# A change to a kernel

A Trainium2 kernel in raw Bass. Each change is traced through the code before it is run; then its result is given, and at the end why.

## The inputs

From the reference program:

~~~python
D_MODEL = 1024
BATCH = 1
SEQ = 512
DEPTH = 1
DEC_BATCH = 8
DEC_SEQ = 8
PAST_LEN = 512
PAGE_SIZE = 128
NSA_HEADS = 8
NSA_KV_HEADS = 2
NSA_GROUP = NSA_HEADS // NSA_KV_HEADS
HEAD_DIM = 64
CMP_LEN = 32
CMP_STRIDE = 16
CMP_HIDDEN = 4 * HEAD_DIM
SEL_BLOCK = 64
SEL_TOP = 16
WINDOW = 512
WIN_Q_BLOCK = 128
SEL_Q_BLOCK = 64
DN_HEADS = 8
DN_HEAD_DIM = 64
CONV_W = 4
DN_CHUNK = 64
NUM_BUCKETS = 32
MAX_DISTANCE = 128
N_GROUPS = 4
EXPERTS_PER_GROUP = 8
N_EXPERTS = N_GROUPS * EXPERTS_PER_GROUP
TOP_K_IN_GROUP = 2
D_EXPERT = D_MODEL // 4
EPS = 1e-6
NEG_INF = -1e30
F32 = jnp.float32
NSA_Q_DIM = NSA_HEADS * HEAD_DIM
NSA_KV_DIM = NSA_KV_HEADS * HEAD_DIM
DN_DIM = DN_HEADS * DN_HEAD_DIM
DN_CONV_DIM = 3 * DN_DIM
MIX_WIDTH = NSA_Q_DIM + DN_DIM
IN_SPLITS = (NSA_Q_DIM, NSA_KV_DIM, NSA_KV_DIM, NSA_KV_DIM, NSA_KV_DIM, NSA_KV_DIM, NSA_KV_DIM,
             3 * NSA_HEADS, DN_CONV_DIM, DN_HEADS, DN_HEADS, DN_DIM)
IN_DIM = sum(IN_SPLITS)
~~~

The reference program's inputs, by name, type and shape:

~~~text
x_prompt: float32 [1, 512, 1024]
x_sample: float32 [8, 8, 1024]
cache_cmp_k: float32 [1, 40, 128, 2, 64]
cache_cmp_v: float32 [1, 40, 128, 2, 64]
cache_sel_k: float32 [1, 40, 128, 2, 64]
cache_sel_v: float32 [1, 40, 128, 2, 64]
cache_win_k: float32 [1, 8, 512, 2, 64]
cache_win_v: float32 [1, 8, 512, 2, 64]
state_delta: float32 [1, 8, 8, 64, 64]
state_conv: float32 [1, 8, 3, 1536]
page_table: int32 [8, 4]
c_prompt: float32 [1, 1024]
c_sample: float32 [8, 1024]
rel_bias: float32 [32, 8]
w_ada: float32 [1, 1024, 6144]
b_ada: float32 [1, 6144]
norm_mix_g: float32 [1, 1024]
norm_ffn_g: float32 [1, 1024]
w_in: float32 [1, 1024, 3368]
cmp_pos_k: float32 [1, 32, 64]
cmp_w1_k: float32 [1, 2048, 256]
cmp_w2_k: float32 [1, 256, 64]
cmp_pos_v: float32 [1, 32, 64]
cmp_w1_v: float32 [1, 2048, 256]
cmp_w2_v: float32 [1, 256, 64]
conv_w: float32 [1, 4, 1536]
dn_a_log: float32 [1, 8]
dn_dt_bias: float32 [1, 8]
dn_norm_g: float32 [1, 64]
w_out: float32 [1, 1024, 1024]
router_group_w: float32 [1, 1024, 4]
router_group_b: float32 [1, 4]
router_expert_w: float32 [1, 1024, 32]
router_expert_b: float32 [1, 32]
expert_w_gate: float32 [1, 32, 1024, 256]
expert_w_up: float32 [1, 32, 1024, 256]
expert_w_down: float32 [1, 32, 256, 1024]
final_norm_g: float32 [1024]
~~~

## The kernel

This version passes the check below. Parts that the changes do not touch are left out, as marked.

~~~python
from contextlib import ExitStack
import math
import numpy as np
import concourse.bass as bass
from concourse import mybir
F32 = mybir.dt.float32
I32 = mybir.dt.int32
ALU = mybir.AluOpType
ACT = mybir.ActivationFunctionType
AX = mybir.AxisListType.X
P = 128
D = 1024
KD = D // P
SEQ = 512
NB = 8
TS = 8
NTOK = SEQ + NB * TS
TILES = 5
PT = SEQ // P
# ... lines 20 to 33 left out
BUCKETS = 32
# ... lines 35 to 57 left out
def bucket_edges():
    half = BUCKETS // 2
# ... lines 60 to 70 left out
        self.eng, self.sem, self.n = eng, sem, 0
# ... lines 72 to 83 left out
def stage_front(nc, m, sb, sem, t, outs):
    PS = m.PS
# ... lines 86 to 91 left out
    x_in, sq, rt, rc, dg_ok, xT_ps, hT_a, hT_v = [sem(f"x_in{i}") for i in range(TILES)], sem("sq"), sem("rt"), sem("rc"), sem("dg_ok"), sem("xT_ps"), sem("hT_a"), sem("hT_v")
# ... lines 93 to 100 left out
    HALF = NTOK // 2
# ... lines 102 to 113 left out
    before = lambda n, e: sum(o == e for o in own[:n + 1])
# ... lines 115 to 122 left out
    with ExitStack() as ctx:
# ... lines 124 to 156 left out
        def evacuate(eng, n, copy, done):
# ... lines 158 to 160 left out
            if chan:
                if g == QG:
                    copy(m.qT[:, i, :].rearrange("p (b n) -> p b n", b=2), PS[:, b:b + 2, 0:HALF]).then_inc(done, 1)
                else:
# ... lines 165 to 167 left out
                    copy(m.xc[:, ch, CW - 1 + SEQ:].rearrange("p (b j) -> p b j", j=TS + CW - 1)[:, :, CW - 1:],
                         PS[:, b + 1, SEQ - HALF:HALF].rearrange("p (b j) -> p b j", j=TS)).then_inc(done, 1)
# ... lines 170 to 246 left out
        def _(pool):
# ... lines 248 to 294 left out
            rows = m.rb_dram.ap().rearrange("v h w -> v (h w)")
            pool.dma_start(m.rb_rep.ap()[0:P, :], rows[0].partition_broadcast(P)).then_inc(rb_out, 16)
            pool.dma_start(m.rb_rep.ap()[P:P + TS, :], rows[1].partition_broadcast(TS)).then_inc(rb_out, 16)
# ... lines 298 to 302 left out
        def _(act):
# ... lines 304 to 312 left out
            def root_mean(i):
                r = ROWS[i]
                act.wait_ge(x_in[i], 16)
                nc.scalar.activation(junk[0:r, :], xt(i)[0:r], ACT.Square, accum_out=ssq[0:r, 0, i:i + 1]).then_inc(sq, 1)
                act.wait_ge(sq, i + 1)
                nc.scalar.activation(ssq[0:r, 1, i:i + 1], ssq[0:r, 0, i:i + 1], ACT.Sqrt, scale=1.0 / D, bias=m.eps[0:r, 0:1]).then_inc(rt, 1)
# ... lines 319 to 327 left out
            for c in range(2):
# ... lines 329 to 333 left out
                for k in range(c * KC, (c + 1) * KC, 2):
                    nc.scalar.activation(hT[:, k, 0:SEQ], hT[:, k, 0:SEQ], ACT.Identity, scale=modT[:, 1, k, 0:1], bias=modT[:, 0, k, 0:1]).then_inc(hT_a, 1)
# ... lines 336 to 345 left out
        def _(dve):
# ... lines 347 to 350 left out
            def scaled_identity(i):
                r = ROWS[i]
                dve.wait_ge(rt, i + 1)
                V.reciprocal(ssq[0:r, 2, i:i + 1], ssq[0:r, 1, i:i + 1]).then_inc(rc, 1)
                dve.wait_ge(rc, i + 1)
                V.tensor_scalar(diag[0:r, i, 0:r], m.ident[0:r, 0:r], ssq[0:r, 2, i:i + 1], None, ALU.mult).then_inc(dg_ok, 1)
# ... lines 357 to 368 left out
            def prompt(k):
                V.tensor_scalar(hT[:, k, 0:SEQ], hT[:, k, 0:SEQ], modT[:, 1, k, 0:1], modT[:, 0, k, 0:1], ALU.mult, ALU.add).then_inc(hT_v, 1)
            for c in range(2):
# ... lines 372 to 376 left out
                V.tensor_tensor(modT[:, :, ks, :], PS[:, 7, c * P:c * P + 2 * KC * NSEQ].rearrange("p (w k s) -> p w k s", w=2, s=NSEQ),
                                vecT[:, 0:2 * KD].rearrange("p (w k) -> p w k", w=2)[:, :, ks].unsqueeze(3).to_broadcast([P, 2, KC, NSEQ]), ALU.add).then_inc(modT_ok, 1)
                dve.wait_ge(modT_ok, 2 * c + 1)
                V.scalar_tensor_tensor(out=modT[:, 1, ks], in0=modT[:, 1, ks], scalar=1.0, in1=vecT[:, 2 * KD:][:, ks].unsqueeze(2).to_broadcast([P, KC, NSEQ]),
                                       op0=ALU.add, op1=ALU.mult).then_inc(modT_ok, 1)
# ... lines 382 to 390 left out
                V.tensor_tensor(by_b, by_b, of(0), ALU.add).then_inc(hT_v, 1)
# ... lines 392 to 413 left out
            for n, (g, i) in enumerate(units):
# ... lines 415 to 419 left out
                if n == ROWS_AFTER:
                    dve.wait_ge(bb_in, 96)
                    dve.wait_ge(b_ps, KD)
                    for j in range(4):
                        V.tensor_tensor(rowsB[strip(j)], PS[strip(j), 6:8, :], rowsB[strip(j)], ALU.add).then_inc(b_ok, 1)
                    dve.wait_ge(b_ok, 4)
                    for j in range(2):
                        V.scalar_tensor_tensor(out=rowsB[strip(j), 1, :], in0=rowsB[strip(j), 1, :], scalar=1.0, in1=gain2[strip(j), :],
                                               op0=ALU.add, op1=ALU.mult).then_inc(b_ok, 1)
        @block.tensor
        def _(pe):
# ... lines 431 to 475 left out
            for i in range(TILES):
                turn(i)
                if i == 0:
                    pe.wait_ge(v_in, 32)
                    nc.tensor.transpose(PS[:, 6, 256:256 + 3 * KD], vecs, m.ident[96:96 + 3 * KD, 96:96 + 3 * KD]).then_inc(v_ps, 1)
# ... lines 481 to 539 left out
NPAD = TILES * P
# ... lines 541 to 551 left out
def keep_busy(nc, bank, lhs, rhs, count):
    for _ in range(count):
        nc.tensor.matmul(bank, lhs, rhs, start=True, stop=True)
# ... lines 555 to 567 left out
def stage_middle(nc, m, sb, sem, t, outs):
    PS = m.PS
# ... lines 570 to 591 left out
    with ExitStack() as ctx:
# ... lines 593 to 595 left out
        sq = tb("sq", [P, 2, NPAD])
# ... lines 597 to 643 left out
        def _(pool):
# ... lines 645 to 649 left out
            for e in range(2):
                rows = slice(e * HD, (e + 1) * HD)
# ... lines 652 to 659 left out
            nc.gpsimd.memset(m.yT[:, :, NTOK:NPAD], 0.0).then_inc(tail_ok, 1)
# ... lines 661 to 688 left out
        def _(act):
            def first_tap(c):
                if c >= 2:
                    act.wait_ge(silu_ok, 2 * (c - 1))
                nc.scalar.activation(acc[:, c % 2, 0:N], m.xc[:, c, 0:N], ACT.Copy, scale=m.convwT[:, c, 0:1]).then_inc(tap_ok, 1)
            def channel(c):
# ... lines 695 to 698 left out
                if c < QK:
# ... lines 700 to 704 left out
                    nc.scalar.activation(sq[:, c % 2, :], m.yT[:, c, :], ACT.Square).then_inc(sq_ok, 1)
# ... lines 706 to 949 left out
def stage_delta(nc, m, sb, sem, t, outs):
    PS = m.PS
# ... lines 952 to 957 left out
    ws_ps, v_ok, sk_ps, so_ps, s_ok, o_ok, zero_ok = [sem("d_" + x) for x in ("ws_ps", "v_ok", "sk_ps", "so_ps", "s_ok", "o_ok", "zero_ok")]
# ... lines 959 to 963 left out
    C = HD
# ... lines 965 to 981 left out
    half = [slice(0, C), slice(C, P)]
    with ExitStack() as ctx:
# ... lines 984 to 1019 left out
        def _(sp):
# ... lines 1021 to 1024 left out
            sp.dma_start(m.h2_dram.ap()[NTOK:NTOK + NT, :], zero[0:NT]).then_inc(zeroed, 16)
            sp.wait_ge(s_ok, C2)
            for e in range(2):
                sp.dma_start(outs[8][0, 0].rearrange("(m e) k v -> e k m v", e=2)[e], S[half[e], :, e]).then_inc(sto, 16)
            sp.wait_ge(ss_ok, M4)
            for mm in range(M4):
                for e in range(2):
                    sp.dma_start(outs[16][0].rearrange("b (m e) k v -> e m k b v", e=2)[e, mm], Sn[half[e], mm]).then_inc(m.state_out, 16)
# ... lines 1033 to 1035 left out
        def _(pool):
            G_ = nc.gpsimd
            link = Chain(pool, pchain)
            def spreads(i):
                v = VAR[i]
                pool.wait_ge(a_ps, i)
                G_.tensor_tensor(r4(gsp), em(g[:, i, :]), over(m.upincC[:, v, :]), ALU.mult).then_inc(sp_ok, 1)
                G_.tensor_tensor(r4(bsp), em(beta[:, i, :]), over(m.identC[:, :]), ALU.mult).then_inc(sp_ok, 1)
                if i >= 2:
                    pool.wait_ge(qk_ok, i - 1)
                G_.tensor_tensor(r4(dm[:, i % 2, :]), em(cum[:, 0, i, :]), over(m.upnegC[:, v, :]), ALU.subtract).then_inc(cn_ok, 1)
                pool.wait_ge(b_ps, i)
                G_.tensor_copy(r3(gbc), bc(g[:, i, :])).then_inc(sp_ok, 1)
            def scaled(i):
# ... lines 1050 to 1052 left out
                G_.tensor_tensor(v3, v3, bc(beta[:, i, :]), ALU.mult).then_inc(kv_ok, 1)
# ... lines 1054 to 1068 left out
            G_.memset(zero, 0.0).then_inc(zero_in, 1)
# ... lines 1070 to 1078 left out
            G_.memset(wm[:, :, :], 0.0).then_inc(zero_ok, 1)
# ... lines 1080 to 1085 left out
            for mm in range(M4):
                for e in range(2):
                    if mm or e:
                        pool.wait_ge(sn_ok, 2 * mm + e)
                    G_.tensor_tensor(Sn[half[e], mm], Ss[half[e], :, mm], egls[half[e], :, 2 * mm + e].unsqueeze(2).to_broadcast([HD, NB, HD]), ALU.mult).then_inc(sn_ok, 1)
        @block.scalar
        def _(act):
# ... lines 1093 to 1115 left out
            def take_out(n):
                i, c = n // 2, n % 2
                act.wait_ge(so_ps, n + 1)
                nc.scalar.copy(o(i)[half[c], :], PS[half[1 - c], 6, :]).then_inc(o_ok, 1)
            def square(i):
                if i:
                    act.wait_ge(o_ss, i)
                act.wait_ge(o_ok, min(2 * i + 2, C2 + 1))
                nc.scalar.activation(osq, o(i), ACT.Square).then_inc(o_sq, 1)
            def root(i):
                act.wait_ge(o_ss, i + 1)
                nc.scalar.activation(oss[:, i, 1, :], oss[:, i, 0, :], ACT.Sqrt, scale=1.0 / HD, bias=m.eps[:, 0:1]).then_inc(o_rt, 1)
# ... lines 1128 to 1180 left out
            for b in range(NB // 2, NB):
                nc.scalar.activation(vm[:, b, :], vf[0:R, :], ACT.Copy, scale=m.bmask[0:R, b:b + 1]).then_inc(vm_a, 1)
# ... lines 1183 to 1185 left out
            nc.scalar.copy(o(PT)[0:R, :].rearrange("p (m e v) -> p e m v", e=2, v=HD), PS[0:R, 6:8, 0:HW].rearrange("p e (m v) -> p e m v", v=HD)).then_inc(o_ok, 1)
# ... lines 1187 to 1191 left out
        def _(dve):
# ... lines 1193 to 1244 left out
            def new_values(n):
# ... lines 1246 to 1250 left out
                V.tensor_tensor(vf[half[c], :], U[half[c], i % 2, :], PS[half[c], 7, :], ALU.subtract).then_inc(v_ok, 1)
# ... lines 1252 to 1334 left out
            for mm in range(M4):
                dve.wait_ge(sn_ok, 2 * mm + 2)
                dve.wait_ge(su_ps, mm + 1)
                V.tensor_tensor(Sn[:, mm], Sn[:, mm], PS[:, mm, :].rearrange("p (b v) -> p b v", v=HD), ALU.add).then_inc(ss_ok, 1)
# ... lines 1339 to 1341 left out
        def _(pe):
# ... lines 1343 to 1446 left out
            def from_state(n):
# ... lines 1448 to 1455 left out
                if n >= 2:
                    pe.wait_ge(o_ok, n - 1)
# ... lines 1458 to 1461 left out
            def to_state(n):
                i, c = n // 2, n % 2
                pe.wait_ge(v_ok, n + 1)
                for mm in range(M4):
                    for e in range(2):
                        last = MM(PS[half[e], 7, mm * HD:(mm + 1) * HD], kg[half[c], i, head(e, mm)], vf[half[c], head(e, mm)], start=True, stop=True)
                last.then_inc(sk_ps, 1)
                for e, mm, _ in blocks[::2]:
                    last = MM(PS[half[1 - c], 6, head(e, mm)], qk[half[c], i, blk(e, mm)], vf[half[c], head(e, mm)],
# ... lines 1471 to 1528 left out
            for mm in range(M4):
                for b in range(NB):
                    for e in range(2):
                        last = MM(PS[0:R, 4 + e, mm * HD:(mm + 1) * HD], wm[half[e], mm, b * R:(b + 1) * R], Ss[half[e], b, mm, :], start=(b == 0), stop=(b == NB - 1))
            last.then_inc(ws_ps, 1)
            pe.wait_ge(qg_ok, PT + 1)
            pe.wait_ge(o_ok, C2)
            pe.wait_ge(s_ok, C2)
            for mm in range(M4):
                for b in range(NB):
                    for e in range(2):
                        last = MM(PS[0:R, 6 + e, mm * HD:(mm + 1) * HD], qgm[half[e], mm, b * R:(b + 1) * R], Ss[half[e], b, mm, :],
# ... lines 1541 to 1549 left out
            keep_busy(nc, PS[:, 5, :], m.ident[:, :], m.yT[:, 0, 0:512], 2)
            pe.wait_ge(vm_v, 1)
            pe.wait_ge(vm_a, NB // 2)
            for mm in range(M4):
                for e in range(2):
                    last = MM(PS[half[e], mm, :], kg[0:R, PT, head(e, mm)], vm[:, :, head(e, mm)], start=True, stop=True)
                last.then_inc(su_ps, 1)
            turn_out(3)
            keep_busy(nc, PS[:, 5, :], m.ident[:, :], m.yT[:, 0, 0:512], 2)
            turn_out(PT)
            keep_busy(nc, PS[:, 6, :], m.ident[:, :], m.yT[:, 0, 0:512], 2)
def stage_attention(nc, m, sb, sem, t, outs):
    PS = m.PS
# ... lines 1563 to 1566 left out
    o_ps, o_ok, chain, pchain = [sem("a_" + x) for x in ("o_ps", "o_ok", "chain", "pchain")]
# ... lines 1568 to 1606 left out
    with ExitStack() as ctx:
# ... lines 1608 to 1619 left out
        rows = [slice(0, HD), slice(HD, P)]
# ... lines 1621 to 1661 left out
        def _(pool):
            G_ = nc.gpsimd
            link = Chain(pool, pchain)
            link(G_.memset(Qs[:, :, :], 0.0))
            for v in range(KV):
                q = Qs[rows[v], :, v * G * TS:(v + 1) * G * TS].rearrange("p b (g t) -> p b g t", g=G)
                src = m.qT[rows[v], :, SEQ:].rearrange("p g (b t) -> p b g t", t=TS)
                for b in range(NB):
                    last = G_.tensor_copy(q[:, b], src[:, b])
                link(last) if v == 0 else last.then_inc(qs_ok, 1)
            pool.wait_ge(qs_ok, 1)
            for u in range(NU):
# ... lines 1674 to 1681 left out
                link(G_.tensor_tensor(gr[:, x, 0:n], gr[:, x, 0:n], of, ALU.mult))
                by = gr[:, x, 0:1].to_broadcast([P, w]) if kind == "s" else gr[:, x, 0:n].unsqueeze(2).to_broadcast([P, n, w])
                G_.tensor_tensor(prob(u), prob(u), by, ALU.mult).then_inc(n_ok, 1)
        @block.scalar
        def _(act):
            gates = Chain(act, sg)
            gates(nc.scalar.activation(gate[:, :, :], m.z[:, :, Z_GL:Z_GL + 24], ACT.Exp, scale=-1.0))
            def soften(u):
# ... lines 1690 to 1692 left out
                if kind == "p":
                    for v in range(KV):
                        row = prob(u)[:, v]
                        last = nc.scalar.activation(row, row, ACT.Exp, scale=-1.0, bias=mx[:, x, v:v + 1], accum_out=l[:, x, v:v + 1])
                elif kind == "c":
                    last = nc.scalar.activation(prob(u), prob(u), ACT.Exp, scale=-1.0)
                else:
                    last = nc.scalar.activation(prob(u), prob(u), ACT.Exp, scale=-1.0, bias=mx[:, x, 0:1], accum_out=l[:, x, 0:1])
# ... lines 1701 to 1720 left out
            def take_outputs(u):
# ... lines 1722 to 1724 left out
                for e in range(2):
                    last = nc.scalar.copy(m.mixT[rows[e], 0:4, SEQ + 2 * a * TS:SEQ + 2 * (a + 1) * TS].rearrange("p m (r t) -> p r m t", r=2),
                                          PS[rows[e], 4 + n % 2, 0:P].rearrange("p (r m e t) -> p e r m t", r=2, e=2, t=TS)[:, e])
# ... lines 1728 to 1740 left out
        def _(dve):
# ... lines 1742 to 1793 left out
            def share(u):
# ... lines 1795 to 1798 left out
                if kind == "c":
                    link(V.tensor_reduce(l[:, x, :], prob(u), AX, ALU.add))
                V.reciprocal(gr[:, x, 0:n], l[:, x, 0:n]).then_inc(gr_ok, 1)
            def outputs(u):
# ... lines 1803 to 1805 left out
                if kind == "p":
                    for v in range(KV):
                        for e in range(2):
                            last = V.tensor_copy(m.mixT[rows[e], 2 * v:2 * v + 2, a * P:(a + 1) * P], b[rows[v]].rearrange("p (c e n) -> p e c n", e=2, n=P)[:, e])
# ... lines 1810 to 1816 left out
                last.then_inc(o_ok, 1)
            take_keys(0)
            dve.wait_ge(sg, 1)
            V.tensor_scalar(gate[:, :, :], gate[:, :, :], 1.0, None, ALU.add).then_inc(sg, 1)
# ... lines 1821 to 1835 left out
        def _(pe):
# ... lines 1837 to 1840 left out
            def keys(s):
                for piece in key_pieces(s):
# ... lines 1843 to 1850 left out
                    if kind == "kn":
                        last = nc.tensor.transpose(bank[:, 0:NB * TS], m.z[0:NB * TS, PT, zc:zc + P], m.ident[0:NB * TS, 0:NB * TS])
                    else:
                        for j in range(4):
                            src = m.z[:, j, zc:zc + P] if kind == "kp" else m.pages[:, (SEL_K, WIN_K)[br - 1], (2 * units[u][2] + r) * PAGES + j, :]
                            last = nc.tensor.transpose(bank[:, j * P:(j + 1) * P], src, m.ident[:, :])
                    last.then_inc(pt_ps, 1)
            def scores(u):
# ... lines 1859 to 1862 left out
                if kind == "p":
                    if a == 0 and g == 0:
                        pe.wait_ge(pt_v if br == SEL else pt_a, 1)
                    for v in range(KV):
                        last = MM(PS[:, b0 + v, 0:w], m.qT[rows[v], g, a * P:(a + 1) * P], KTp[rows[v], br - 1, 0:w], start=True, stop=True)
                elif kind == "c":
                    for h in range(G):
                        for v in range(KV):
                            last = MM(PS[:, b0 + v, h * NCMP:(h + 1) * NCMP], m.qT[rows[v], h, a * P:(a + 1) * P], m.kcT[rows[v], 0:NCMP], start=True, stop=True)
                else:
                    if br == CMP and a == 0:
                        pe.wait_ge(qs_ok, 1)
                    for r in range(2):
                        b = 2 * a + r
                        if br == CMP:
                            last = MM(PS[rows[r], b0, 0:NCMP], Qs[:, b, :], m.kcT[:, (1 + b) * NCMP:(2 + b) * NCMP], start=True, stop=True)
                        else:
                            if r == 0:
                                pe.wait_ge(pt_v, taken(at(("ks", u, 1))))
                            MM(PS[rows[r], b0, :], Qs[:, b, :], KTs[:, key_units.index(u) % KRING, r, :], start=True, stop=True)
                    if br != CMP:
                        for r in range(2):
                            b = 2 * a + r
                            last = MM(PS[rows[r], b0 + 1, 0:TS], Qs[:, b, :], KTn[:, br - 1, b * TS:(b + 1) * TS], start=True, stop=True)
                last.then_inc(s_ps, 1)
            def turn(u):
                kind, br, a, g = units[u]
                pe.wait_ge(n_ok, u + 1)
                for piece in turn_pieces(u):
# ... lines 1892 to 1894 left out
                    if kind == "p":
                        for j in range(2 * x, min(2 * x + 2, a + 1)):
                            for v in range(KV):
                                q = 2 * (j - 2 * x) + v
                                last = nc.tensor.transpose(bank[:, q * P:(q + 1) * P], prob(u)[:, v, j * P:(j + 1) * P], m.ident[:, :])
                    elif kind == "c":
                        for h in range(G):
                            last = nc.tensor.transpose(bank[0:NCMP, h * P:(h + 1) * P], prob(u)[:, x * G + h, :], m.ident[:, :])
                    elif br == CMP:
                        last = nc.tensor.transpose(bank[0:NCMP, 0:P], prob(u), m.ident[:, :])
                    elif x == 0:
                        for j in range(4):
                            last = nc.tensor.transpose(bank[:, j * P:(j + 1) * P], prob(u)[:, j * P:(j + 1) * P], m.ident[:, :])
                    else:
                        last = nc.tensor.transpose(bank[0:TS, 0:P], prob(u)[:, PAST:LS], m.ident[:, :])
                    last.then_inc(pt_ps, 1)
            def values(u):
                kind, br, a, g = units[u]
                pe.wait_ge(pt_a, taken(last_of(u)))
                if first(u) and out_of(u) >= 2:
                    pe.wait_ge(o_ok, out_of(u) - 1)
                bank = PS[:, 6 + out_of(u) % 2, :]
                if kind == "p":
                    x = 384 if br == SEL else 640
                    for j in range(a + 1):
                        for v in range(KV):
                            last = MM(bank[rows[v], g * P:(g + 1) * P], m.z[:, j, x + v * HD:x + (v + 1) * HD], pT(u)[:, (KV * j + v) * P:(KV * j + v + 1) * P],
                                      start=(br == SEL and g == 0 and j == 0), stop=(br == WIN and j == a), skip_group_check=True)
                elif kind == "c":
                    for v in range(KV):
                        last = MM(bank[rows[v], :], vc(0)[:, v * HD:(v + 1) * HD], pT(u)[0:NCMP, v * 4 * P:(v + 1) * 4 * P], start=False, stop=False, skip_group_check=True)
                else:
# ... lines 1927 to 1930 left out
                    for j in range(1 if br == CMP else 5):
                        for r in range(2):
# ... lines 1933 to 1935 left out
                            last = MM(bank[rows[r], 0:P], pT(u)[0:kw, j * P + r * 64:j * P + (r + 1) * 64], val,
                                      start=(br == CMP), stop=(br == WIN and j == 4), skip_group_check=True)
                last.then_inc(o_ps, 1)
            def finish(u):
                n = at(("o", u, 0))
                free(n)
                pe.wait_ge(o_ok, out_of(u) + 1)
                nc.tensor.transpose(PS[:, 4 + n % 2, 0:P], oS[:, :, :].rearrange("p u d -> p (u d)"), m.ident[:, :]).then_inc(pt_ps, 1)
            for s in range(STEPS):
                keys(s)
                if s == 0:
                    keep_busy(nc, PS[:, 7, :], m.ident[:, :], m.qT[:, 0, 0:512], 2)
# ... lines 1948 to 1956 left out
TOPK = 2
NOV = TOPK * NTOK // (T + 1)
NT = NE + NOV
RING = 6
KOV = -(-NTOK // T) - 1
# ... lines 1962 to 1967 left out
LAST_ROW = TOPK * NTOK + NT - 1
# ... lines 1969 to 1975 left out
def load_w_out(sp, m, t):
    for half in range(2):
        cols = slice(half * 512, (half + 1) * 512)
        sp.dma_start(w_out_parts(m)[:, :, cols], t["w_out"][0].rearrange("(c p) n -> p c n", p=P)[:, :, cols]).then_inc(m.wo_in[half], 16)
def stage_moe(nc, m, sb, sem, t, outs):
    PS = m.PS
    XR = 3
    x_in = [sem(f"r_x_in{i}") for i in range(TILES)]
    mod_in, mods_in, rw_in, rw_ok, split_ok, h_out = sem("r_mod_in"), sem("r_mods_in"), sem("r_rw_in"), sem("r_rw_ok"), sem("r_split_ok"), sem("r_h_out")
    y_ps, x2_ok, sq_ok, rt_ok, h_ok, hT_ps, hT_ok, lg_ps = [sem("r_" + x) for x in ("y_ps", "x2_ok", "sq_ok", "rt_ok", "h_ok", "hT_ps", "hT_ok", "lg_ps")]
    chain, pch, exp_in, exp_ok, cnt_ok, cnt_ps, rank_ps = [sem("r_" + x) for x in ("chain", "pch", "exp_in", "exp_ok", "cnt_ok", "cnt_ps", "rank_ps")]
    lg_ok, ovf_ok, base_ps, put_ok, ids_ps, ids_ok, te_ok, choice_ok = [sem("r_" + x) for x in ("lg_ok", "ovf_ok", "base_ps", "put_ok", "ids_ps", "ids_ok", "te_ok", "choice_ok")]
    gu_in, wd_in = [sem(f"gu_in{s}") for s in range(RING)], [sem(f"wd_in{s}") for s in range(RING)]
# ... lines 1989 to 1995 stand in the diff
    with ExitStack() as ctx:
        def tb(name, shape, dt=F32):
            return ctx.enter_context(nc.sbuf_tensor(name, shape, dt))
        wo = w_out_parts(m)
        modr = tb("mod_r", [P, SLOT])
        mod = modr[:, :].rearrange("p (v k n) -> p v k n", v=2, k=3)
# ... lines 2002 to 2005 left out
        at_slot = m.aux[:, 0:TOPK * TILES * T].rearrange("p (x s) -> p x s", s=T)
        at_tile = tmp_late[:, 0:TOPK * TILES * NT].rearrange("p (x j) -> p x j", j=NT)
        bige = tmp_late[0:1, D:D + NOV * NE].rearrange("p (o e) -> p o e", e=NE)
        diag = m.aux[:, 0:TOPK * TILES * P].rearrange("p (c i n) -> p c i n", c=TOPK, n=P)
# ... lines 2010 to 2012 left out
        mod_f = end[:, 0:2 * D].rearrange("p (v k n) -> p v k n", v=2, k=1)
        fg, junk = end[:, 2 * D:3 * D], end[:, 5 * D:6 * D]
        moved = end[:, 3 * D:5 * D].rearrange("p (s n) -> p s n", s=2)
        rows = [a[:, 0:TILES * D].rearrange("p (i n) -> p i n", n=D) for a in (m.ring[:, 2], modr[:, :])]
# ... lines 2017 to 2019 left out
        he = spare[:, 0:HALF].rearrange("p (s c n) -> p s c n", s=2, c=DC)
        sg = spare[:, HALF:D].rearrange("p (s n) -> p s n", s=2)
# ... lines 2022 to 2027 left out
        it = tb("it", [P, T], I32)
        iot, iof, far = tb("iot", [P, T]), tb("iof", [P, NT]), tb("far", [T, NT])
        val = tb("val", [P, TOPK, TILES])
        put, puti = tb("put", [P, 2, TOPK, TILES]), tb("puti", [P, TOPK, TILES], I32)
        to, fro, ids = tb("to", [T, NT]), tb("fro", [T, NT]), tb("ids", [T, 2, NT], I32)
# ... lines 2033 to 2043 left out
        be = tb("be", [P, 2, NE])
# ... lines 2045 to 2048 left out
        def _(sp):
# ... lines 2050 to 2074 left out
            for i in range(PT):
                sp.dma_start(m.x2[:, i, :], t["x_prompt"][0, i * P:(i + 1) * P, :]).then_inc(x_in[i], 16)
            sp.dma_start(m.x2[0:NB * TS, PT, :], t["x_sample"].rearrange("b j d -> (b j) d")).then_inc(x_in[PT], 16)
# ... lines 2078 to 2094 left out
                    load_gate_up(n)
                if n > RING:
                    sp.wait_ge(dn_ps, n - RING)
                    load_down(n - 1)
            sp.wait_ge(dn_ps, NT - RING + 1)
            spread_rows(sp, m, mod_f, 5, 1, f_in)
# ... lines 2101 to 2107 stand in the diff
            for i in range(TILES):
                sp.wait_ge(o_ok, i + 1)
                to_out = outs[0][0, i * P:(i + 1) * P, :] if i < PT else outs[1].rearrange("b j d -> (b j) d")
                sp.dma_start(to_out, m.x2[0:ROWS[i], i, :]).then_inc(out_done, 16)
            sp.wait_ge(out_done, 16 * TILES)
        @block.gpsimd
        def _(pool):
            G_ = nc.gpsimd
            link = Chain(pool, pch)
            def ints(dst, n, step, base, parts=0):
                rows = slice(0, dst.shape[0])
                link(G_.iota(it[rows, 0:n], pattern=[[step, n]], base=base, channel_multiplier=parts))
                link(G_.tensor_copy(dst, it[rows, 0:n]))
# ... lines 2121 to 2129 left out
            ints(far[:, :], NT, 1, TOPK * NTOK + 1, FAR)
            for c in range(TOPK):
                ints(val[:, c, :], TILES, P, c * NTOK + 1, 1)
            pool.wait_ge(rw_in, 16 * 4)
            link(G_.tensor_copy(rw[:, :, 0:NG], rwg.rearrange("p (k n) -> p k n", k=KD)))
            G_.tensor_copy(rw[:, :, NG:], rwe.rearrange("p (k n) -> p k n", k=KD)).then_inc(rw_ok, 1)
            def gather(n):
# ... lines 2137 to 2139 left out
                pool.indirect_dma_start(xr[:, n % XR, :], None, m.h2_dram.ap(), bass.IndirectOffsetOnAxis(ap=ids[:, 0, j:j + 1], axis=0),
                                        bounds_check=NTOK + NT - 1, oob_is_err=False).then_inc(r_in[n % XR], 16)
            def scatter(n):
                pool.wait_ge(yr_ok, n + 1)
                j = tile_of(n)
                pool.indirect_dma_start(m.ys_dram.ap(), bass.IndirectOffsetOnAxis(ap=ids[:, 1, j:j + 1], axis=0), yr[:, n % 2, :], None,
                                        bounds_check=LAST_ROW, oob_is_err=False).then_inc(y_out[n % 2], 16)
            pool.wait_ge(h_out, 16 * TILES)
            pool.wait_ge(ids_ok, 1)
            for n in range(NT + XR + 1):
                if n < NT:
# ... lines 2151 to 2156 stand in the diff
            def y(i):
                r, b = ROWS[i], 2 * (i % 2)
                if i >= 2:
                    pe.wait_ge(x2_ok, i - 1)
                if i < PT:
                    for half in range(2):
                        if i == 0:
                            pe.wait_ge(m.wo_in[half], 16)
                        for c in range(8):
                            last = MM(PS[0:r, b + half, :], m.mixT[:, c, i * P:i * P + r], wo[:, c, half * HALF:(half + 1) * HALF], start=(c == 0), stop=(c == 7))
                else:
                    for c in range(8):
                        for half, side in enumerate((R, Q)):
                            last = MM(PS[side, b, :], m.mixT[:, c, i * P:i * P + r], wo[:, c, half * HALF:(half + 1) * HALF], start=(c == 0), stop=(c == 7))
                last.then_inc(y_ps, 1)
            def turn_rows(j):
# ... lines 2173 to 2176 left out
                for k in range(KD):
                    last = nc.tensor.transpose(PS[:, 4 + k // 4, (k % 4) * P:(k % 4) * P + r], h2[0:r, j, k * P:(k + 1) * P], m.ident[0:r, 0:r])
# ... lines 2179 to 2189 left out
            def counts():
# ... lines 2191 to 2204 left out
                for x in range(TOPK * TILES):
                    r = ROWS[x % TILES]
                    last = MM(PS[R, 4, 0:NT], at_slot[0:r, x, :], at_tile[0:r, x, :], start=(x == 0), stop=(x == TOPK * TILES - 1))
                last.then_inc(ids_ps, 1)
            def turn(n):
# ... lines 2210 to 2212 left out
                for c in range(KD):
                    last = nc.tensor.transpose(PS[:, n % 2, c * T:(c + 1) * T], xr[:, n % XR, c * P:(c + 1) * P], m.ident[R, R])
# ... lines 2215 to 2235 left out
            def hidden_turn(n):
# ... lines 2237 to 2239 left out
                for c in range(DC):
                    last = nc.tensor.transpose(PS[:, 4 + n % 2, c * T:(c + 1) * T], he[Q, n % 2, c, :], m.ident[Q, Q])
                last.then_inc(h_ps, 1)
            def down_products(n):
# ... lines 2244 to 2252 left out
                def products():
                    for c in range(DC):
                        s = dict(start=(c == 0), stop=(c == DC - 1))
                        MM(PS[R, b, :], heT[:, n % 2, c, :], wd[:, c, 0:HALF], **s)
                        last = MM(PS[Q, b, :], heT[:, n % 2, c, :], wd[:, c, HALF:], **s)
# ... lines 2258 to 2279 left out
                if n:
                    hidden_turn(n - 1)
                if n + 1 < NT:
                    turn(n + 1)
                if n:
                    down_products(n - 1)
# ... lines 2286 to 2297 stand in the diff
        @block.scalar
        def _(act):
            act.dma_start(rwg, t["router_group_w"][0].rearrange("(p k) n -> p (k n)", k=KD)).then_inc(rw_in, 16)
            act.dma_start(rwe, t["router_expert_w"][0].rearrange("(p k) n -> p (k n)", k=KD)).then_inc(rw_in, 16)
            act.dma_start(rb[:, 0:NG], t["router_group_b"][0].partition_broadcast(P)).then_inc(rw_in, 16)
            act.dma_start(rb[:, NG:], t["router_expert_b"][0].partition_broadcast(P)).then_inc(rw_in, 16)
            for i in range(TILES):
                r = ROWS[i]
                if i == PT:
                    act.wait_ge(y_ps, TILES)
                    act.wait_ge(rw_ok, 1)
                    nc.scalar.copy(h2[R, PT, HALF:D], PS[Q, 2 * (PT % 2), :]).then_inc(split_ok, 1)
                act.wait_ge(x2_ok, i + 1)
                nc.scalar.activation(h2[0:r, i, :], m.x2[0:r, i, :], ACT.Square, accum_out=ssq[0:r, 0, i:i + 1]).then_inc(sq_ok, 1)
                act.wait_ge(sq_ok, i + 1)
                nc.scalar.activation(ssq[0:r, 1, i:i + 1], ssq[0:r, 0, i:i + 1], ACT.Sqrt, scale=1.0 / D, bias=m.eps[0:r, 0:1]).then_inc(rt_ok, 1)
# ... lines 2314 to 2319 left out
            def take_down(n):
# ... lines 2321 to 2323 left out
                nc.scalar.copy(yr[:, n % 2, 0:HALF], PS[R, 6 + n % 2, :])
                nc.scalar.copy(yr[:, n % 2, HALF:D], PS[Q, 6 + n % 2, :]).then_inc(yr_ok, 1)
            act.wait_ge(te_ok, 1)
            for n in range(NT):
# ... lines 2328 to 2333 left out
                if n == RING:
                    act.wait_ge(choice_ok, 1)
                    for c in range(TOPK):
                        for i in range(TILES):
                            last = nc.scalar.activation(diag[:, c, i, :], m.ident[:, :], ACT.Copy, scale=m.choice[:, c, i:i + 1])
                    last.then_inc(diag_ok, 1)
            nc.scalar.activation(wgt[:, 0:1], m.eps[:, 2:3], ACT.Sqrt)
# ... lines 2341 to 2347 stand in the diff
        @block.vector
        def _(dve):
            V = nc.vector
            link = Chain(dve, chain)
            by_p = lambda a: a.rearrange("r (p k) -> r p k", k=KD)
            def residual(i):
# ... lines 2354 to 2357 left out
                else:
                    dve.wait_ge(rw_ok, 1)
                    V.tensor_tensor(h2[R, i, 0:HALF], PS[R, b, :], mod[R, v, 0, 0:HALF], ALU.mult)
                    dve.wait_ge(split_ok, 1)
                    link(V.tensor_tensor(h2[R, i, HALF:D], h2[R, i, HALF:D], mod[R, v, 0, HALF:D], ALU.mult))
                V.tensor_tensor(m.x2[0:r, i, :], m.x2[0:r, i, :], h2[0:r, i, :], ALU.add).then_inc(x2_ok, 1)
# ... lines 2364 to 2367 left out
            def modulated(i):
# ... lines 2369 to 2371 left out
                link(V.scalar_tensor_tensor(out=ht[0:r, :], in0=m.x2[0:r, i, :], scalar=ssq[0:r, 2, i:i + 1], in1=mod[0:r, v, 2, :], op0=ALU.mult, op1=ALU.mult))
                V.tensor_tensor(h2[0:r, i, :].rearrange("r (k p) -> r p k", k=KD), by_p(ht[0:r, :]), by_p(mod[0:r, v, 1, :]), ALU.add).then_inc(h_ok, 1)
            def take_logits(i):
                r = ROWS[i]
                dve.wait_ge(lg_ps, i + 1)
                V.tensor_tensor(lg[0:r, i, :], PS[0:r, 6 + i % 2, 0:NG + NE], rb[0:r, :], ALU.add).then_inc(lg_ok, 1)
# ... lines 2378 to 2380 left out
            V.tensor_scalar(cst[:, :], own[:, :], -1.0, float(T * (NE - 1)), ALU.mult, ALU.add)
# ... lines 2382 to 2408 left out
            link(V.tensor_scalar(a4[:, :, :], a4[:, :, :], -1.0, -NEG, ALU.add, ALU.mult))
            link(V.tensor_tensor(lm[:, :, :].rearrange("p i (g e) -> p i g e", g=NG), lg[:, :, NG:].rearrange("p i (g e) -> p i g e", g=NG),
                                 a4[:, :, :].unsqueeze(3).to_broadcast([P, TILES, NG, EPG]), ALU.add))
            for c in range(TOPK):
                link(V.tensor_reduce(p12[:, c, :], lm[:, :, :], AX, ALU.max))
                first_of(E[:, c], lm[:, :, :], p12[:, c, :], tmp[:, :, :], NE)
                if c == 0:
                    link(V.scalar_tensor_tensor(out=lm[:, :, :], in0=E[:, 0], scalar=2 * NEG, in1=lm[:, :, :], op0=ALU.mult, op1=ALU.add))
            link(V.memset(E[NB * TS:P, :, PT, :], 0.0))
            V.tensor_tensor(C[:, :, :], E[:, 0], E[:, 1], ALU.add).then_inc(cnt_ok, 1)
# ... lines 2419 to 2423 left out
            link(V.tensor_reduce(ovf[0:NE, :], big[0:NE, :], AX, ALU.add))
# ... lines 2425 to 2427 left out
            V.tensor_tensor(slot[:, :, :], ranks, by_e(own), ALU.add)
# ... lines 2429 to 2431 left out
            link(V.tensor_tensor(slot[:, :, :], slot[:, :, :], tmp[:, :, :], ALU.add))
            link(V.tensor_tensor(E[:, :, :, :], E[:, :, :, :], slot[:, :, :].unsqueeze(1).to_broadcast([P, 2, TILES, NE]), ALU.mult))
            link(V.tensor_reduce(posf[:, :, :], E[:, :, :, :], AX, ALU.add))
            each = lambda a: a.rearrange("p c i -> p (c i)")
            spread = lambda a, n: each(a).unsqueeze(2).to_broadcast([P, TOPK * TILES, n])
            every = lambda a, n: a.unsqueeze(1).to_broadcast([P, TOPK * TILES, n])
# ... lines 2438 to 2447 left out
            link(V.scalar_tensor_tensor(out=to[:, :], in0=held, scalar=-1.0, in1=to[:, :], op0=ALU.add, op1=ALU.add))
            link(V.tensor_scalar(fro[:, :], to[:, :], float(NTOK), -float(NTOK), ALU.is_ge, ALU.mult))
            link(V.tensor_tensor(fro[:, :], fro[:, :], to[:, :], ALU.add))
# ... lines 2451 to 2453 left out
            link(V.tensor_reduce(tef[:, :], bige, AX, ALU.add))
# ... lines 2455 to 2458 left out
            link(V.tensor_reduce(wgt[:, :], e5[:, :, 0:NG], AX, ALU.add))
            link(V.tensor_scalar(s1[:, :], e5[:, :, NG], 1.0, None, ALU.add))
# ... lines 2461 to 2484 left out
                    take_x(n + 1)
                hidden(n)
            take_hidden(NT - 1)
            def add(i):
                r, v, b = ROWS[i], VAR[i], 2 * (i % 4)
                if i == 0:
# ... lines 2491 to 2501 stand in the diff
                link(V.reciprocal(ssq[0:r, 2, i:i + 1], ssq[0:r, 1, i:i + 1]))
                V.scalar_tensor_tensor(out=m.x2[0:r, i, :], in0=m.x2[0:r, i, :], scalar=ssq[0:r, 2, i:i + 1], in1=fg[0:r, :], op0=ALU.mult, op1=ALU.mult).then_inc(o_ok, 1)
# ... lines 2504 to 2511 stand in the diff
    with ExitStack() as ctx:
        def sb(name, shape, dt=F32):
            return ctx.enter_context(nc.sbuf_tensor(name, shape, dt))
        held = []
        def sem(name):
            held.append(nc.alloc_semaphore(name))
            return held[-1]
# ... lines 2519 to 2524 left out
        m.PS = ctx.enter_context(nc.psum_tensor("PS", [P, 8, 512], F32))
# ... lines 2526 to 2529 left out
        m.ident = sb("ident", [P, P])
        m.ones = sb("ones", [P, P])
        m.before = sb("before", [P, P])
# ... lines 2533 to 2535 left out
        m.h2_dram = nc.dram_tensor("h2_dram", [NTOK + NT, D], F32)
        m.ys_dram = nc.dram_tensor("ys_dram", [LAST_ROW + 1, D], F32)
        m.choice = sb("choice", [P, TOPK, TILES])
        m.te = sb("te", [1, 2, NOV], I32)
        m.pt = sb("pt", [1, NB * PAGES], I32)
        m.mixT = sb("mixT", [P, 8, NTOK])
        m.late = sb("late", [P, 2 * NB * PAGES * P])
        m.rb_dram = nc.dram_tensor("rb_dram", [2, H, RB_W], F32)
        m.rb_rep = nc.dram_tensor("rb_rep", [P + TS, H * RB_W], F32)
        m.mod_dram = nc.dram_tensor("mod_dram", [NSEQ, 6 * D], F32)
        with ExitStack() as att:
            m.z = att.enter_context(nc.sbuf_tensor("z", [P, TILES, ZW], F32))
            m.qT = att.enter_context(nc.sbuf_tensor("qT", [P, G, NTOK], F32))
# ... lines 2549 to 2571 left out
            m.V = att.enter_context(nc.sbuf_tensor("V", [P, 2, NB * PAGES, P], F32))
# ... lines 2573 to 2576 left out
        m.x2 = sb("x2", [P, TILES, D])
# ... lines 2578 to 2603 left out
~~~

## The check

Each version is built for the chip and then run in the instruction-level simulator with its race detector on. The run must end, and the outputs must be finite and agree with the reference within bounds. A version can fail by a data race, a semaphore race, a deadlock, NaN or inf, wrong values, a read of memory that it has not written, or a refusal by the build. The simulator fills memory that was never written with NaN and refuses most reads of bytes that still belong to an earlier tile. The race detector takes semaphore waits and drains, with what follows from them, as order. Queue order serves between TensorE's matmuls and transposes, except in the row-tile case below; on another engine it does not order a compute instruction's write after an earlier compute instruction's read, whatever the distance. It also counts as data races, when nothing orders them, two engines on one PSUM bank and 32-partition quadrant, reads included; two matmuls from different row tiles of one tiling mode into one bank and quadrant; and two Pool instructions in which different Q7 cores both read or both write the same 16 partitions, the cores being counted from each operand's start partition. A wait on an engine's compute instruction covers its earlier compute instructions. Most reads of SBUF or PSUM bytes last written under another tensor's name are refused, padding included.

## Change 1, to the kernel above

~~~diff
--- before.py
+++ after.py
@@ -1989,7 +1989,8 @@
     r_in, y_out = [sem(f"e_r_in{i}") for i in range(XR)], [sem(f"e_y_out{i}") for i in range(2)]
     t_ps, t_ok, gu_ps, silu_ok, he_ok, h_ps, heT_ok, dn_ps, yr_ok = [sem("e_" + x) for x in ("t_ps", "t_ok", "gu_ps", "silu_ok", "he_ok", "h_ps", "heT_ok", "dn_ps", "yr_ok")]
     f_in, row_in = sem("f_in"), [sem(f"f_row_in{i}") for i in range(TILES)]
-    diag_ok, f_ps, a_ok, sq, rt, o_ok, out_done = [sem("f_" + x) for x in ("diag_ok", "f_ps", "a_ok", "sq", "rt", "o_ok", "out_done")]
+    diag_ok, f_ps, mv_ok, a_ok, sq, rt, o_ok, out_done = [sem("f_" + x) for x in ("diag_ok", "f_ps", "mv_ok", "a_ok", "sq", "rt", "o_ok", "out_done")]
+    half_in, last_ok = sem("f_half_in"), sem("f_last_ok")
     R = slice(0, T)
     Q = slice(T, 2 * T)
     HALF = D // 2
@@ -2101,7 +2102,11 @@
             sp.dma_start(fg, t["final_norm_g"].partition_broadcast(P)).then_inc(f_in, 16)
             for k in range(2):
                 sp.wait_ge(y_out[k], 16 * ((NT - k + 1) // 2))
-            for i in range(TILES):
+            for c in range(TOPK):
+                sp.dma_start(rows[c][:, 0, 0:HALF], m.ys_dram.ap()[c * NTOK:c * NTOK + P, 0:HALF]).then_inc(half_in, 16)
+            for c in range(TOPK):
+                sp.dma_start(rows[c][:, 0, HALF:D], m.ys_dram.ap()[c * NTOK:c * NTOK + P, HALF:D]).then_inc(row_in[0], 16)
+            for i in range(1, TILES):
                 r = ROWS[i]
                 for c in range(TOPK):
                     sp.dma_start(rows[c][0:r, i, :], m.ys_dram.ap()[c * NTOK + i * P:c * NTOK + i * P + r, :]).then_inc(row_in[i], 16)
@@ -2151,6 +2156,9 @@
                     gather(n)
                 if n > XR:
                     scatter(n - XR - 1)
+            for i in range(PT):
+                pool.wait_ge(mv_ok, i + 1)
+                G_.tensor_tensor(m.x2[:, i, :], m.x2[:, i, :], moved[:, i % 2, :], ALU.add).then_inc(a_ok, 1)
         @block.tensor
         def _(pe):
             MM = nc.tensor.matmul
@@ -2286,12 +2294,18 @@
             hidden_turn(NT - 1)
             down_products(NT - 1)
             pe.wait_ge(diag_ok, 1)
+            keep_busy(nc, PS[:, 3, :], m.ident[:, :], m.x2[:, 0, 0:HALF], 8)
             for i in range(TILES):
                 r, b = ROWS[i], 2 * (i % 4)
-                pe.wait_ge(row_in[i], 16 * TOPK)
+                if i == 0:
+                    pe.wait_ge(half_in, 16 * TOPK)
+                else:
+                    pe.wait_ge(row_in[i], 16 * TOPK)
                 if i >= 4:
-                    pe.wait_ge(a_ok, i - 3)
+                    pe.wait_ge(mv_ok, i - 3)
                 for half in range(2):
+                    if i == 0 and half == 1:
+                        pe.wait_ge(row_in[0], 16 * TOPK)
                     for c in range(TOPK):
                         last = MM(PS[0:r, b + half, :], diag[0:r, c, i, 0:r], rows[c][0:r, i, half * HALF:(half + 1) * HALF], start=(c == 0), stop=(c == 1))
                     last.then_inc(f_ps, 1)
@@ -2341,7 +2355,10 @@
             take_down(NT - 1)
             for i in range(TILES):
                 r = ROWS[i]
-                act.wait_ge(a_ok, i + 1)
+                if i < PT:
+                    act.wait_ge(a_ok, i + 1)
+                else:
+                    act.wait_ge(last_ok, 1)
                 nc.scalar.activation(junk[0:r, :], m.x2[0:r, i, :], ACT.Square, accum_out=ssq[0:r, 0, i:i + 1]).then_inc(sq, 1)
                 act.wait_ge(sq, i + 1)
                 nc.scalar.activation(ssq[0:r, 1, i:i + 1], ssq[0:r, 0, i:i + 1], ACT.Sqrt, scale=1.0 / D, bias=m.eps[0:r, 0:1]).then_inc(rt, 1)
@@ -2491,11 +2508,15 @@
                     dve.wait_ge(f_ps, 1)
                     link(V.tensor_tensor(moved[0:r, 0, 0:HALF], PS[0:r, b, :], mod_f[0:r, v, 0, 0:HALF], ALU.mult))
                     dve.wait_ge(f_ps, 2)
-                    link(V.tensor_tensor(moved[0:r, 0, HALF:D], PS[0:r, b + 1, :], mod_f[0:r, v, 0, HALF:D], ALU.mult))
+                    V.tensor_tensor(moved[0:r, 0, HALF:D], PS[0:r, b + 1, :], mod_f[0:r, v, 0, HALF:D], ALU.mult).then_inc(mv_ok, 1)
                 else:
                     dve.wait_ge(f_ps, 2 * i + 2)
-                    link(V.tensor_tensor(moved[0:r, i % 2, :], PS[0:r, b:b + 2, :].rearrange("p b n -> p (b n)"), mod_f[0:r, v, 0, :], ALU.mult))
-                V.tensor_tensor(m.x2[0:r, i, :], m.x2[0:r, i, :], moved[0:r, i % 2, :], ALU.add).then_inc(a_ok, 1)
+                    if i >= 2:
+                        dve.wait_ge(a_ok, i - 1)
+                    V.tensor_tensor(moved[0:r, i % 2, :], PS[0:r, b:b + 2, :].rearrange("p b n -> p (b n)"), mod_f[0:r, v, 0, :], ALU.mult).then_inc(mv_ok, 1)
+                if i == PT:
+                    dve.wait_ge(mv_ok, TILES)
+                    V.tensor_tensor(m.x2[0:r, i, :], m.x2[0:r, i, :], moved[0:r, i % 2, :], ALU.add).then_inc(last_ok, 1)
             def scale(i):
                 r = ROWS[i]
                 dve.wait_ge(rt, i + 1)
@@ -2504,8 +2525,9 @@
             dve.wait_ge(f_in, 16 * (SPREAD_DMAS + 1))
             for i in range(TILES):
                 add(i)
-                if i:
-                    scale(i - 1)
+                if i >= 2:
+                    scale(i - 2)
+            scale(PT - 1)
             scale(PT)
 def build(nc, ins, outs):
     t = ins
~~~

### Trace

1. The diff, in order.
 - Semaphores: `mv_ok`, `half_in` and `last_ok` are added.
 - SP: the load of tile 0 of `rows[0]` and `rows[1]` is split into columns 0:512 (`half_in`) and 512:1024 (`row_in[0]`). Tiles 1..4 are as before.
 - Pool: four adds `m.x2[:, i, :] += moved[:, i % 2, :]`, waiting on `mv_ok` and incrementing `a_ok`.
 - PE: eight filler matmuls go into bank 3, reading `m.x2[:, 0, 0:512]`. Tile 0 waits per half. Tile 4 waits on `mv_ok` in place of `a_ok`.
 - ACT: tile 4's square waits on `last_ok`; tiles 0..3 stay on `a_ok`.
 - DVE: products increment `mv_ok`, with a wait on `a_ok` before `moved` is reused. Only tile 4 is added on DVE.
 - DVE: `scale` runs two tiles behind `add`.

2. SP split. For c = 0 the DRAM rows are 0:128 and for c = 1 they are 576:704, the same rows as the removed `c * NTOK + i * P` at i = 0. The two column ranges cover 1024 exactly. `half_in` receives 2 × 16 = 32 and `row_in[0]` receives 32. PE waits `16 * TOPK` = 32 on each, so no partial DMA count can satisfy either wait; the Trainium skill's DMA page says only the full count means the data landed. `row_in[1..4]` still get 32 each. No bytes are missing.

3. Could these DMAs overwrite ring slot 2 or `modr` while something still reads them? Both sets follow the unchanged `sp.wait_ge(y_out[k], 16 * ((NT - k + 1) // 2))`. NT = 32 + 1152 // 65 = 49 (T = 64), so the values are 16·25 and 16·24, every scatter. Each scatter follows `yr_ok`, hence the down product of its tile. Slot 2's last tile, 44, is among them. The split moves no DMA ahead of these waits.

4. Filler into bank 3. It sits after `hidden_turn(NT - 1)`, `down_products(NT - 1)` and `pe.wait_ge(diag_ok, 1)`, but ahead of the wait on `half_in`. Can an engine still be reading bank 3? Printed uses in the expert loop are banks 0–1 (`n % 2`), 4–5 and 6–7, so 2–3 are left for the gate and up products. The gate/up readers are ACT's silu and DVE's `hidden`, which feed `he`; the final transpose consumes `he[Q, ...]`, so it must come after `hidden(NT - 1)`. Its wait lines, 2237–2239, are left out, but it cannot give right values without that order. Work that can still be open is `take_down(47)` on bank 7 and `take_down(48)` on bank 6. Bank 3 is not among them. The data dependence closes this.

5. The filler reads `m.x2[:, 0, 0:512]`, all 128 partitions of tile 0, written by `residual(0)` in full since ROWS[0] is a prompt tile. PE has long since transposed `h2` made from that x2. The next write of these bytes is Pool's add at i = 0. Pool waits `mv_ok >= 1`; DVE raises that after `f_ps >= 2`; PE raises `f_ps` on tile 0's matmuls, issued after the filler. The Trainium skill's TensorE page states that matmuls complete in program order, so the read is finished. Tile 1 then overwrites bank 3 with `start=(c == 0)`, same engine, 128-row operands, so no row-tile clash.

6. Counts on `mv_ok`. Tile 0: the first half goes through `link`, which orders it, and the second half increments to 1. Tiles 1..4 bring it to 2..5. All increments come from DVE. Does PE at i = 4 reuse banks 0–1 too early? It waits `mv_ok >= 4 - 3 = 1`, raised by the read of bank 1. The read of bank 0 is earlier on DVE and covered by that increment. Closed.

7. Pool adds.
 - i = 0: wait `mv_ok >= 1`, read `moved[:, 0]`, `a_ok` = 1.
 - i = 1: wait 2, read `moved[:, 1]`, `a_ok` = 2.
 - i = 3: wait 4, read `moved[:, 1]`, `a_ok` = 4.

 All operands are fp32 SBUF, so the rule barring GpSimd from PSUM is respected. `moved` is a view of `end` both when DVE writes it and when Pool reads it. Every operand starts at partition 0, so each Q7 core stays on its own 16 partitions. The earlier writer of x2 is DVE's residual, ahead of `mv_ok` on DVE.

8. Reuse of `moved`. Is slot 0 overwritten by tile 2 before Pool reads tile 0? `dve.wait_ge(a_ok, i - 1)` gives 1 at i = 2, 2 at i = 3 and 3 at i = 4. Those are the completions of Pool's adds 0, 1 and 2 on slots 0, 1 and 0. Exact match. At i = 1 slot 1 is fresh.

9. Tile 4 on DVE. `moved[0:64, 0]` is written with `mv_ok` = 5, then `dve.wait_ge(mv_ok, TILES)` waits 5 and the add follows. That closes the same-engine read-after-write which the Trainium skill's VectorE page says the automatic DRAIN after each op does not. Pool's range is `range(PT)`, so tile 4 is added once. ACT's final trip waits `last_ok >= 1`, the only increment.

10. ACT and the scale order. ACT needs `a_ok` 1..4 and then `last_ok`; `rt` reaches 1..5 in that order. DVE runs add 0, 1, 2, scale 0, add 3, scale 1, add 4, scale 2, then `scale(PT - 1)` = 3 and scale 4. Each tile is scaled once in ascending order, so SP's `o_ok >= i + 1` still names the right tile. `scale(i)` overwrites x2 tile i after `rt >= i + 1`, which follows ACT's read, which follows Pool's write, or DVE's for tile 4. Ordered.

11. Is there a cycle? add(2) needs Pool add 0, which needs only `mv_ok` 1. PE tile 4 needs only `mv_ok` 1. scale(0) needs ACT's tile 0, which needs `a_ok` 1. Pool reaches its adds after the scatter loop, whose last scatters need `yr_ok` from `take_down(NT - 1)`, ahead of ACT's final loop. Nothing waits on a later instruction of its own queue.

12. Three more semaphores are allocated against the 256 on the core, of which some are reserved. The total cannot be formed, as other allocations and any release are left out. No SBUF or PSUM grows.

13. Forecast: no fault stands in the printed lines. The riskiest new access is Pool's read and DVE's reuse of `moved`, closed by `dve.wait_ge(a_ok, i - 1)` together with `pool.wait_ge(mv_ok, i + 1)`. The filler into bank 3 comes next, closed by the dependence through `he`. The version is expected to pass.

Verdict before the run: it passes the check (chance of passing: 88 in 100).

### Result

The version passed the check. It also gave the right result on a Trainium2 chip.

## Why change 1 passed

A near version failed with a semaphore race:

~~~text
SemaphoreRace: DVE (I-12688) increments semaphore 175:f_a_ok from 4 to 5 and is not ordered after Activation (I-12028)'s wait for it >= 4, which can be met by Pool (I-9240) (incremented it to 4) and also by this update: on hardware the wait may pass after either.
~~~

From that version to this one:

~~~diff
--- before.py
+++ after.py
@@ -1991,5 +1991,5 @@
     f_in, row_in = sem("f_in"), [sem(f"f_row_in{i}") for i in range(TILES)]
     diag_ok, f_ps, mv_ok, a_ok, sq, rt, o_ok, out_done = [sem("f_" + x) for x in ("diag_ok", "f_ps", "mv_ok", "a_ok", "sq", "rt", "o_ok", "out_done")]
-    half_in = sem("f_half_in")
+    half_in, last_ok = sem("f_half_in"), sem("f_last_ok")
     R = slice(0, T)
     Q = slice(T, 2 * T)
@@ -2356,5 +2356,8 @@
             for i in range(TILES):
                 r = ROWS[i]
-                act.wait_ge(a_ok, i + 1)
+                if i < PT:
+                    act.wait_ge(a_ok, i + 1)
+                else:
+                    act.wait_ge(last_ok, 1)
                 nc.scalar.activation(junk[0:r, :], m.x2[0:r, i, :], ACT.Square, accum_out=ssq[0:r, 0, i:i + 1]).then_inc(sq, 1)
                 act.wait_ge(sq, i + 1)
@@ -2514,5 +2517,5 @@
                 if i == PT:
                     dve.wait_ge(mv_ok, TILES)
-                    V.tensor_tensor(m.x2[0:r, i, :], m.x2[0:r, i, :], moved[0:r, i % 2, :], ALU.add).then_inc(a_ok, 1)
+                    V.tensor_tensor(m.x2[0:r, i, :], m.x2[0:r, i, :], moved[0:r, i % 2, :], ALU.add).then_inc(last_ok, 1)
             def scale(i):
                 r = ROWS[i]
~~~

The riskiest place is the hand-off of tiles 3 and 4 to ScalarE. Pool adds tiles 0 to 3 and raises `a_ok` to 4; VectorE adds tile 4. VectorE's waits in `add(4)` are `dve.wait_ge(f_ps, 2 * i + 2)`, which TensorE meets by its matmuls, `dve.wait_ge(a_ok, i - 1)`, which is 3 at i = 4, and `dve.wait_ge(mv_ok, TILES)`, which VectorE meets by its own products. None of them covers Pool's add of tile 3.

In the near version tile 4's add also ended in `.then_inc(a_ok, 1)`. With `a_ok` at 3, either engine could supply the fourth count. ScalarE's wait for 4 could then pass on VectorE's increment, and `ACT.Square` could read tile 3 before Pool's add. The message names this pair: Pool incrementing to 4, VectorE from 4 to 5, against ScalarE's wait for >= 4. No run of the near version on a chip is shown, so wrong values there are not observed.

Here tile 4 ends in `.then_inc(last_ok, 1)` and ScalarE takes `act.wait_ge(last_ok, 1)` for it. `a_ok` then has Pool as its only source, so a value of i + 1 means add i is done. The deciding rule, from the message, is that a wait must not be satisfiable by one engine's increment and also, in its place, by an unordered increment of another engine. The passing run on the chip is a separate observation.

The trace in hindsight. The forecast was right. Steps 7, 9 and 10 decided it: Pool takes `a_ok` to 4, `last_ok` has "the only increment", and ScalarE waits for `a_ok` 1..4 and then `last_ok`. The trace never asked what would happen if VectorE shared `a_ok`, so the reason for the second semaphore stayed unstated; step 8's wait of 3 at i = 4 shows that Pool's add 3 is uncovered. Steps 3 and 4 rested on left-out lines: the value of T, the ring slot of a tile and the gate and up banks. Step 12 could form no semaphore total. The run settles the bank 3 and semaphore-count doubts for the check, and the result on the chip was right too.

To carry over. When a change splits a loop's producers between two engines, check for each counting wait whether the other engine's increment could supply the missing count before the intended one; here a separate semaphore for the last tile excludes it.
